# A change to a kernel

A Trainium2 kernel in Tile. Each change is traced through the code before it is run; then its result is given, and at the end why.

## The inputs

From the reference program:

~~~python
D_MODEL = 1024
BATCH = 1
SEQ = 256
DEPTH = 2
N_A = DEPTH // 2
N_B = DEPTH - N_A
MEM_LEN = 256
MEM_HEADS = 4
MEM_HEAD_DIM = D_MODEL // 8
MEM_WIDTH = MEM_HEADS * MEM_HEAD_DIM
CONV_DIM = D_MODEL
CONV_WIDTH = 3
FOX_HEADS = 8
FOX_HEAD_DIM = D_MODEL // FOX_HEADS
FOX_WIDTH = FOX_HEADS * FOX_HEAD_DIM
D_FF = ((8 * D_MODEL // 3 + 255) // 256) * 256
Q_BLOCK = 128
RMS_EPS = 1e-6
NEG_INF = float(np.finfo(np.float32).min)
DEPTH_2 = 1
N_DIFF_HEADS = 4
DIFF_HEAD_DIM = 64
DIFF_WIDTH = N_DIFF_HEADS * 2 * DIFF_HEAD_DIM
N_MLA_HEADS = 4
MLA_NOPE_DIM = 128
MLA_ROPE_DIM = 64
MLA_QK_DIM = MLA_NOPE_DIM + MLA_ROPE_DIM
MLA_V_DIM = 128
MLA_Q_RANK = 384
MLA_KV_RANK = 256
MLA_WIDTH = N_MLA_HEADS * MLA_V_DIM
MIX_WIDTH = DIFF_WIDTH + MLA_WIDTH
IN_WIDTH = 3 * DIFF_WIDTH + MLA_Q_RANK + MLA_KV_RANK + MLA_ROPE_DIM
IN_SPLITS = [DIFF_WIDTH, 2 * DIFF_WIDTH, 3 * DIFF_WIDTH,
             3 * DIFF_WIDTH + MLA_Q_RANK, 3 * DIFF_WIDTH + MLA_Q_RANK + MLA_KV_RANK]
def setup_inputs(seed=0):
    out = dict(first_inputs(seed))
    for name, value in second_inputs(seed + 1).items():
        if name != "x":
            out[name + "_2"] = value
    for name, value in third_inputs(seed + 2).items():
        if name != "x":
            out[name + "_3"] = value
    return out
def setup_inputs(seed=0):
    import zlib
    import numpy as np
    out = dict(_drawn_inputs(seed))
    spreads = {}
    factors = {'mem_norm': 7.947,
     'kv_norm': 4.986,
     'g_q_lat_2': 3.062,
     'rel_bias_3': 2.693,
     'norm_mix_w_3': 5.851,
     'norm_ffn_w_3': 12.444,
     'a_log_3': 3.061,
     'dt_bias_3': 8.0,
     'gdn_norm_w_3': 8.0,
     'q_norm_w_3': 8.0,
     'k_norm_w_3': 8.0,
     'router_b_3': 37.893,
     'b1_3': 23.916,
     'b2_3': 64.0}
    for name, (base, spread) in spreads.items():
        noise = np.random.default_rng([zlib.crc32(name.encode()), seed]).standard_normal(out[name].shape)
        drawn = base * np.exp(spread * noise) if base else spread * noise
        out[name] = __import__('jax').numpy.asarray(drawn.astype(out[name].dtype))
    for name, factor in factors.items():
        out[name] = (out[name] * factor).astype(out[name].dtype)
    return out
~~~

## The kernel

This version passes the check below. Parts that the changes do not touch are left out, as marked.

~~~python
import math
from contextlib import ExitStack, nullcontext
from itertools import chain
import numpy as np
import concourse.bacc as bacc
import concourse.bass as bass
import concourse.tile as tile
from concourse import mybir
from concourse.bass_utils import run_bass_kernel_spmd
F32 = mybir.dt.float32
F32R = mybir.dt.float32r
BF16 = mybir.dt.bfloat16
# ... lines 13 to 22 left out
UNIT = 1024
WAIT = 6
RAWS = 5
BIGS = 4
SMALLS = 64
# ... lines 28 to 40 left out
def cat(units):
    u = list(units)
    if len(u) % 2:
        u.append(np.zeros((128, UNIT), np.float32))
    return np.stack(u).reshape(-1, 2, 128, UNIT).transpose(0, 2, 1, 3).reshape(-1, 128, 2 * UNIT)
def chop(w):
    return w.reshape(-1, 128, w.shape[-1] // UNIT, UNIT).transpose(0, 2, 1, 3).reshape(-1, 128, UNIT)
def staggered(gu, dn):
    o = []
    for j in range(NF + 1):
        if j < NF:
            o += [gu[j][:, :UNIT], gu[j][:, UNIT:]]
# ... lines 53 to 55 left out
def modw(w):
    return cat(w.reshape(8, 128, 6, UNIT).transpose(2, 0, 1, 3).reshape(48, 128, UNIT))
# ... lines 58 to 68 left out
    o, at = {}, 0
# ... lines 70 to 74 left out
CM, CMW = offsets([("iota", 128), ("before", 128), ("twice", 128), ("expert", 1), ("tie", 1),
# ... lines 76 to 91 left out
    for qb, at, n in ((0, 0, 128), (1, 128, 256)):
# ... lines 93 to 117 left out
    same = p[:, None] // 64 == p[None, :] // 64
# ... lines 119 to 141 left out
def const_moe():
# ... lines 143 to 147 left out
    put("iota", p[None, :])
    put("before", p[:, None] < p[None, :])
    put("twice", p[None, :] % SMALLS)
# ... lines 151 to 153 left out
    put("base", np.where(np.arange(32) < BIGS, 128, SMALLS)[None, :])
# ... lines 155 to 301 left out
class Modulated(Norm):
# ... lines 303 to 307 left out
    def step(s, c):
        s.sums(c)
        s.net.nc.scalar.activation(s.xa[:, c], s.x[:, c], AF.Copy, scale=s.a[:, c:c + 1])
# ... lines 311 to 332 left out
    def statistics(s, after=None):
# ... lines 334 to 346 left out
class Net:
    def __init__(s, nc, tc, ctx, I, O):
        s.nc, s.tc, s.I, s.O = nc, tc, I, O
        E = ctx.enter_context
        s.cp = E(tc.tile_pool(name="cp", bufs=1))
        s.wp = E(tc.tile_pool(name="wp", bufs=1))
        s.xp = E(tc.tile_pool(name="xp", bufs=1))
# ... lines 354 to 387 left out
    def raw(s, ap):
        w = s.wp.tile([128, 2 * UNIT], F32, name="raw", tag="raw", bufs=RAWS)
# ... lines 390 to 393 left out
    def both(s, w):
        t = s.parted()
        for i in range(2):
            for j in range(2):
                c = slice(i * UNIT + j * UNIT // 2, i * UNIT + (j + 1) * UNIT // 2)
                s.split(t[0][:, c], t[1][:, c], w[:, c])
            yield tuple(z[:, i * UNIT:(i + 1) * UNIT] for z in t)
    def parted(s):
        return [s.hp.tile([128, 2 * UNIT], F32R, name=n, tag=n, bufs=PARTS) for n in ("whi", "wlo")]
    def split(s, hi, lo, x):
        a = s.nc.scalar.activation(hi, x, AF.Copy)
# ... lines 405 to 411 left out
    def xparts(s):
        return [s.xp.tile([128, 8, T + 2], F32R, name=n, tag="xg" + n[1], bufs=1) for n in ("xh", "xl")]
    def gain1(s, hi, lo, x, g, c):
        h = hi[:, c, :T]
        s.nc.scalar.activation(h, x[:, c], AF.Copy, scale=g[:, c:c + 1])
# ... lines 417 to 457 left out
    def tables(s, name, after=None):
# ... lines 459 to 465 left out
        return s.xp.tile([128, 8, T], F32, name="x", tag="x", bufs=2)
    def chunks(s, x):
        return [x[:, c] for c in range(8)]
    def ffn(s, nm, w, residual, start=None):
        nc = s.nc
        xg = nm.parts
        acc = s.acc()
        act = {}
        def up(j):
# ... lines 475 to 479 left out
            if j == 0 and start is None:
                s.projs([next(w), next(w)], xg, ps)
            else:
                for i in range(2):
                    s.projs([next(w)], xg, ps[i:i + 1])
# ... lines 485 to 490 left out
            (g, _), (u, _) = ps
# ... lines 492 to 532 left out
        def f(c, p):
            s.nc.vector.scalar_tensor_tensor(xn[:, c], p, 0.5, x[:, c], op0=ALU.mult, op1=ALU.add)
            then(c)
        return f
    def full_step(s, x, xn, then):
        def f(c, p):
            s.nc.vector.tensor_add(xn[:, c], p, x[:, c])
            then(c)
        return f
    def gated_step(s, x, gate, xn, then):
        def f(c, p):
            s.nc.vector.scalar_tensor_tensor(xn[:, c], p, gate[:, c:c + 1], x[:, c], op0=ALU.mult,
                                             op1=ALU.add)
            then(c)
        return f
    def projs(s, us, xg, ps):
        for k in range(8):
            ks = slice(k * 128, k * 128 + 128)
            for w, (p, first) in zip(us, ps):
                s.mm3(p, (w[0][:, ks], w[1][:, ks]), (xg[0][:, k], xg[1][:, k]), first and k == 0, k == 7)
    def proj(s, w, xg, p, first=True):
        s.projs([w], xg, [(p, first)])
# ... lines 555 to 573 left out
    def attend(s, h, logits, vs, out, scale=1.0, causal=True, rows=slice(0, 128), deep=2):
# ... lines 575 to 579 left out
        if causal:
            for qb in range(2):
                nc.vector.tensor_reduce(m[:, qb:qb + 1], lg[:, qb, :ns[qb]], axis=AX.X, op=ALU.max,
                                        negate=True)
        else:
            nc.vector.tensor_reduce(m[:, 0:2], lg, axis=AX.X, op=ALU.max, negate=True)
# ... lines 586 to 596 left out
    def weigh(s, h, e, vs, out, causal=True, rows=slice(0, 128), deep=2):
# ... lines 598 to 606 left out
        nc.scalar.activation(pT[:, 0], pt[:, 0], AF.Copy)
# ... lines 608 to 639 left out
        for at, m, k in ((0, 8, "mg"), (8, n - 8, "y")):
# ... lines 641 to 644 left out
    def memory_attention(s, w, xg, r, mk, mv, out):
        for h in range(4):
            p = s.bank("qmp", (128, 256))
            s.proj(next(w), xg, p)
# ... lines 649 to 656 left out
    def block1(s, x, following):
        nc, I = s.nc, s.I
# ... lines 659 to 677 left out
        def memory():
            ms = s.ap.tile([128, 8, T], F32, name="mem", tag="mem", bufs=1)
            for _ in range(WAIT):
# ... lines 681 to 693 left out
        xg, r = nm.parts, nm.rstd
        w = s.stream("wain")
        y = s.parts(12)
        def out(h, p):
            s.split(*y[8 + h], p)
        s.memory_attention(w, xg, r, mk, mv, out)
# ... lines 700 to 702 left out
        for c in range(8):
            p = s.bank("up", (128, 256))
            s.proj(next(w), xg, p)
# ... lines 706 to 708 left out
            s.proj(next(w), xg, p)
# ... lines 710 to 718 left out
            s.proj(next(w), xg, p)
# ... lines 720 to 765 left out
        xg, r = nm.parts, nm.rstd
        w = s.stream("wbq")
        y = s.parts(12)
        s.memory_attention(w, xg, r, mk, mv, out=lambda h, p: s.split(*y[8 + h], p))
# ... lines 770 to 772 left out
        for h in range(8):
            p = s.bank("qp", (128, 256))
            s.proj(next(w), xg, p)
# ... lines 776 to 795 left out
    def log1p_exp(s, z, w, tags=("B", "C", "D")):
        nc = s.nc
        e, t, q = (s.sp.tile(list(z.shape), F32, name=n, tag=g) for n, g in
                   zip(("l1e", "l1t", "l1q"), tags))
# ... lines 800 to 829 left out
    def modulation(s, name, bname):
# ... lines 831 to 833 left out
        for n in range(6):
            a = s.xp.tile([128, 1024], F32, name="macc", tag="macc", bufs=1)
            for k in range(8):
                if k % 2 == 0:
                    r = s.raw(s.I[name][n * 4 + k // 2])
                w = r[:, k % 2 * UNIT:(k % 2 + 1) * UNIT]
# ... lines 840 to 844 left out
                if k == 7:
                    for h in range(2):
# ... lines 847 to 851 left out
                        nc.vector.tensor_reduce(mod[:, ns], p, axis=AX.X, op=ALU.add)
# ... lines 853 to 868 left out
    def turned(s, w, nm, out, name):
# ... lines 870 to 874 left out
        s.nc.scalar.activation(out, p, AF.Copy)
    def latent(s, w, n, nm, gain, name):
        nc = s.nc
        t = s.ap.tile([128, n, T], F32, name=name, tag=name)
        ps = [s.bank("latp", (128, T + 2)) for _ in range(n)]
        s.projs([next(w) for _ in range(n)], nm.parts, [(p, True) for p in ps])
# ... lines 881 to 898 left out
    def block2(s, nm, following):
        nc, I = s.nc, s.I
# ... lines 901 to 933 left out
        for c in range(6):
# ... lines 935 to 939 left out
            if c < 4:
                nc.scalar.activation(qn[:, c], p, AF.Copy)
            else:
                t = s.sp.tile([128, T], F32, name="qr", tag="D")
                nc.scalar.activation(t, p, AF.Copy)
# ... lines 945 to 947 left out
        for h in range(4):
# ... lines 949 to 952 left out
            nc.scalar.activation(kn[:, h], p, AF.Copy)
# ... lines 954 to 967 left out
        at = (slice(0, 128), slice(128, 384))
        for h in range(4):
# ... lines 970 to 976 left out
            for i in range(2):
# ... lines 978 to 984 left out
                for qb in range(2):
# ... lines 986 to 988 left out
                    nc.vector.tensor_reduce(m[:, j:j + 1], l[:, at[qb]], axis=AX.X, op=ALU.max,
# ... lines 990 to 1001 left out
            def out(p, h=h):
                o = s.sp.tile([128, T], F32, name="do", tag="C")
                nc.vector.tensor_copy(o, p)
                r = s.rstd(o, 128, [o], name="dr")
                nc.vector.scalar_tensor_tensor(o, o, gd, r, op0=ALU.mult, op1=ALU.mult)
                s.split(*y[h], o)
# ... lines 1008 to 1032 left out
    def deltanet(s, w, nm, between):
# ... lines 1034 to 1044 left out
        early = [s.bank("cvp", (128, T + 2)) for _ in range(2)]
        s.projs([next(w) for _ in range(2)], nm.parts, [(a, True) for a in early])
# ... lines 1047 to 1067 left out
        same = s.c("same")
# ... lines 1069 to 1138 left out
        LT, S, TT, Y = (tile(n, (2, 4, 64)) for n in ("LT", "S", "TT", "Y"))
# ... lines 1140 to 1149 left out
        def diagonal(x, y):
            for i in range(2):
                nc.scalar.activation(x[half[i], :, half[i]], y[half[i]], AF.Copy)
# ... lines 1153 to 1157 left out
        for t in range(2):
            diagonal(SB[:, t], S[:, t])
            nc.scalar.activation(TT[:, t], quad("s1p", f"acc{t}", SB[:, t], lambda h: s.c("id64")),
                                 AF.Copy)
        for b in range(1, 5):
# ... lines 1163 to 1166 left out
            for t in range(2):
                p = quad("yp", f"acc{t}", BB[:, t], lambda h: TT[:, t, h])
                nc.scalar.activation(Y[:, t], p, AF.Copy)
# ... lines 1170 to 1181 left out
        nc.scalar.activation(Y[snd[0], :, :, a], p[snd[0]], AF.Copy)
# ... lines 1183 to 1186 left out
        nc.scalar.activation(S[fst[0], :, :, b], p[fst[0]], AF.Copy, scale=-1.0)
        nc.vector.tensor_scalar(S[fst[1], :, :, b], p[fst[1]], -1.0, None, op0=ALU.mult)
        for t in range(2):
# ... lines 1190 to 1192 left out
            for h in range(4):
                nc.scalar.activation(kd[:, t, h], p[:, h], AF.Copy, scale=dk[:, t, h:h + 1])
# ... lines 1195 to 1210 left out
        for h in range(4):
# ... lines 1212 to 1216 left out
            for t in range(2):
                nc.scalar.activation(R[:, t, h], p[:, t], AF.Copy, scale=beta[:, t, h:h + 1])
        s.tables(LN_EXP, sl)
        state = None
        for n in range(4):
# ... lines 1222 to 1224 left out
            if state is not None:
# ... lines 1226 to 1229 left out
                for h in range(4):
                    nc.scalar.activation(e[r, h], p[r, h], AF.Copy, scale=ebr[r, t, h:h + 1])
# ... lines 1232 to 1235 left out
            nc.scalar.activation(u[r, t], p[r], AF.Copy)
# ... lines 1237 to 1249 left out
            if state is not None:
# ... lines 1251 to 1253 left out
                for h in range(4):
                    nc.scalar.activation(o[r, t, h], p[r, h], AF.Copy, scale=eg[r, t, h:h + 1])
# ... lines 1256 to 1258 left out
            if state is None:
                nc.scalar.activation(o[r, t], p[r], AF.Copy)
# ... lines 1261 to 1270 left out
        for t, h in TH:
            nc.scalar.activation(o[:, t, h], o[:, t, h], AF.Copy, scale=f[:, t, h:h + 1])
# ... lines 1273 to 1285 left out
    def sparse_attention(s, w, nm):
# ... lines 1287 to 1291 left out
        rr = s.sp.tile([8, 512], F32, name="rr", tag="e", bufs=s.EB)
        nc.vector.tensor_copy(rr, p[0:8])
        rd = s.tc.dram_tile([8, 512], F32, name="rd")
        nc.scalar.dma_start(rd, rr)
# ... lines 1296 to 1372 left out
            def out(p, h=h):
                hs = slice((h % 2) * 64, (h % 2) * 64 + 64)
                s.split(hi[hs, h // 2], lo[hs, h // 2], p)
# ... lines 1376 to 1379 left out
        nc, I = s.nc, s.I
# ... lines 1381 to 1416 left out
    def moe(s, x, nm, ctx):
        nc, I = s.nc, s.I
        mm = nc.tensor.matmul
        mod = s.mods["wmod"]
        mp = ctx.enter_context(s.tc.tile_pool(name="mp", bufs=1))
        s.ps = ctx.enter_context(s.tc.tile_pool(name="pm", bufs=1, space=PSUM))
        s.sp = mp
        aux = lambda n, w: s.bank(n, w, "aux", 2)
# ... lines 1425 to 1440 left out
            nc.vector.max(m8[:, t], l[:, t])
        v4 = m8[:, :, 3:4].to_broadcast(list(W))
        nc.vector.tensor_tensor(gt, l, v4, op=ALU.is_gt)
        nc.vector.tensor_tensor(eq, l, v4, op=ALU.is_equal)
        nc.vector.tensor_reduce(sc[:, 0:2], gt, axis=AX.X, op=ALU.add)
        for t in range(2):
            nc.vector.tensor_tensor_scan(pre[:, t], ones[:, :32], eq[:, t], sc[:, t:t + 1],
                                         op0=ALU.mult, op1=ALU.add)
        nc.vector.scalar_tensor_tensor(eq, pre, 4.0, eq, op0=ALU.is_le, op1=ALU.mult)
        nc.vector.tensor_add(sel, gt, eq)
        sel4 = mp.tile([128, 2, 4, 32], F32, name="sel4", tag="GT", bufs=8)
        nc.vector.tensor_copy(sel4, sel[:, :, None, :].to_broadcast([128, 2, 4, 32]))
        cp = aux("cntp", (128, 64))
        for t in range(2):
            mm(cp[:, 0:32], ones[:, :128], sel[:, t], start=t == 0, stop=t == 1, skip_group_check=True)
        for t in range(2):
            mm(cp[:, 32:33], sel4[:, t].rearrange("p a b -> p (a b)"), ones[:, 0:1], start=t == 0,
               stop=t == 1, skip_group_check=True)
        sT = mp.tile([32, 256], F32, name="sT", tag="GT", bufs=8)
        tp = aux("selT", (128, 2, 128))
        for t in range(2):
            nc.tensor.transpose(tp[0:32, t], sel[:, t], ident)
        nc.scalar.activation(sT, tp[0:32].rearrange("p a b -> p (a b)"), AF.Copy)
        kr, kc, more, rank, perm = tl("kr", (128, 32)), tl("kc", (128, 1)), tl("more", (128, 32)), tl(
            "rank", (128, 1)), tl("perm", (128, 32))
        nc.vector.scalar_tensor_tensor(kc, cp[:, 32:33], 32.0, k_("tie"), op0=ALU.mult, op1=ALU.add)
        nc.vector.scalar_tensor_tensor(kr, cp[:, 0:32], 32.0, k_("ties"), op0=ALU.mult, op1=ALU.add)
        nc.vector.tensor_scalar(more, kr, kc, None, op0=ALU.is_gt)
        nc.vector.tensor_reduce(rank, more, axis=AX.X, op=ALU.add)
        nc.vector.tensor_scalar(perm, k_("iota")[:, 0:32], rank, None, op0=ALU.is_equal)
        pp = aux("ordp", (128, 3, 32))
        for t in range(2):
            mm(pp[:, t], sT[:, t * 128:t * 128 + 128], perm[0:32], start=True, stop=True)
        mm(pp[:, 2], k_("expert")[0:32].to_broadcast([32, 128]), perm[0:32], start=True, stop=True)
        sr = tl("sr")
        nc.vector.tensor_copy(sr, pp[:, 0:2])
        order = tl("order", (128, 32), mybir.dt.int32)
        nc.vector.tensor_copy(order, pp[:, 2])
        s.places(pos, sr, k_("before"))
        nm.finish()
        h = nm.xa
        hh = s.xp.tile([128, 2, 1024], F32R, name="hh", tag="xgh", bufs=1)
        hl = s.xp.tile([128, 2, 1024], F32R, name="hl", tag="x", bufs=2)
        for t in range(2):
            for i in range(2):
                p = aux("htp", (128, 4, 128))
                for k in range(4):
                    nc.tensor.transpose(p[:, k], h[:, 4 * i + k, t * 128:(t + 1) * 128], ident)
                cs = slice(i * 512, i * 512 + 512)
                s.split(hh[:, t, cs], hl[:, t, cs], p.rearrange("p a b -> p (a b)"))
        for t in range(2):
            nc.vector.tensor_scalar(sc[:, 2 + t:3 + t], m8[:, t, 0:1], -1.0, None, op0=ALU.mult)
            nc.scalar.activation(ex[:, t], l[:, t], AF.Exp, bias=sc[:, 2 + t:3 + t])
            nc.vector.scalar_tensor_tensor(gate[:, t], ex[:, t], 1.0, sel[:, t], op0=ALU.mult,
                                           op1=ALU.mult, accum_out=sc[:, 4 + t:5 + t])
        nc.vector.reciprocal(sc[:, 6:8], sc[:, 4:6])
        for t in range(2):
            nc.vector.tensor_scalar(gate[:, t], gate[:, t], sc[:, 6 + t:7 + t], None, op0=ALU.mult)
        p = aux("gatp", (128, 2, 128))
        for t in range(2):
            nc.tensor.transpose(p[0:32, t], gate[:, t], ident)
        gT = tl("gT", (32, 256))
        nc.vector.tensor_copy(gT, p[0:32].rearrange("p a b -> p (a b)"))
        p = aux("gater", W)
        for t in range(2):
            mm(p[:, t], gT[:, t * 128:t * 128 + 128], perm[0:32], start=True, stop=True)
        ghl = mp.tile([128, 2, 32, 2], F32R, name="ghl")
        nc.vector.tensor_copy(ghl[:, :, :, 0], p)
        nc.vector.tensor_sub(ghl[:, :, :, 1], p, ghl[:, :, :, 0].bitcast(F32))
        X, GT, GS, Y, A = {}, {}, {}, {}, {}
        def scatter(r, G):
            p = aux("gtp", (128, 512))
            q, g = p[:, 0:256], p[:, 256:258]
            for t in range(2):
                nc.tensor.transpose(q[:, t * 128:t * 128 + 128], G.bitcast(F32)[:, t], ident)
            for t in range(2):
                mm(g, G[:, t], ghl[:, t, r], start=t == 0, stop=t == 1, skip_group_check=True)
            GT[r] = mp.tile([128, 256], F32R, name="GT", tag="GT", bufs=8)
            GS[r] = mp.tile([128, 1], F32, name="gs", tag="gs", bufs=8)
            def out(r=r):
# ... lines 1521 to 1547 stand in the diff
        expert = {}
        def fetch(what, r, k):
            d, n = (I["wmoe1"], 8) if what == "up" else (I["wmoe2"], 4)
            if r == 0:
                return raw(d[k])
            if r not in expert:
                expert[r] = nc.values_load(order[0:1, r:r + 1], engines=(mybir.EngineType.SP,), min_val=0,
# ... lines 1555 to 1570 stand in the diff
            w = fetch(what, r, k)
            if not big(r) and k == 1:
                return True, (w,)
            t = s.parted()
            s.split(*t, w)
            return False, t
        def terms(r, x, plain, w):
            if big(r):
                return (x[0], w[0]), (x[0], w[1]), (x[1], w[0])
            return ((x.bitcast(F32), w[0]),) if plain else ((x, w[0]), (x, w[1]))
        steps = {}
        def at(r, slot, *fs):
            steps.setdefault((r + slot // 12, slot % 12), []).extend(fs)
        def run(r, slot):
            for f in steps.pop((r, slot), ()):
                f()
        def pair_of(step, r, slot, behind=2):
            at(r, slot, lambda: at(r, slot + behind, step()))
        P = {}
        def up(r):
            p = P[r] = s.bank("p1", (128, 2048), "up", 1)
            for k in range(8):
                x = tuple(z[:, k] for z in X[r]) if big(r) else X[r][:, k]
                ts = terms(r, x, *parts("up", r, k))
                for j, (xi, wi) in enumerate(ts):
                    for n in range(4):
                        ns = slice(n * 512, n * 512 + 512)
                        mm(p[:, ns], xi, wi[:, ns], start=k == 0 and j == 0, stop=False,
                           skip_group_check=True)
                    if j == 0:
                        run(r, k)
            for n in range(4):
                ns = slice(n * 512, n * 512 + 512)
                mm(p[:, ns], er[:, n // 2, r:r + 1].to_broadcast([128, 128]),
                   b1[:, n % 2 * 512:n % 2 * 512 + 512], start=False, stop=True, skip_group_check=True)
        def down(q, r, tag="p2"):
            a = A.pop(q)
            p = P[q] = s.bank("p2", (128, 1024), tag, 1)
            for u in range(4):
                t = parts("down", q, u)
                for i in range(2):
                    k = 2 * u + i
                    xk = tuple(z[:, k] for z in a) if big(q) else a[:, k]
                    ts = terms(q, xk, *t)
                    for j, (xi, wi) in enumerate(ts):
                        for n in range(2):
                            c = i * UNIT + n * 512
                            mm(p[:, n * 512:n * 512 + 512], xi, wi[:, c:c + 512], start=k == 0 and j == 0,
                               stop=k == 7 and j == len(ts) - 1, skip_group_check=True)
                    if i == j == 0:
                        run(r, 8 + u)
                run(r, 8 + u)
                yield
        def bound(b, g, u):
            nc.vector.tensor_scalar(b[:, 0:1024], g, 7.0, None, op0=ALU.min)
            nc.vector.tensor_scalar(b[:, 1024:2048], u, 7.0, -7.0, op0=ALU.min, op1=ALU.max)
        def silu(r):
            nc.scalar.activation(A[r][:, 0:1024], A[r][:, 0:1024], AF.Silu, scale=ALPHA)
        def gated(r):
            b = A[r]
            nc.vector.scalar_tensor_tensor(b[:, 1024:2048], b[:, 1024:2048], 1.0, b[:, 0:1024], op0=ALU.add,
                                           op1=ALU.mult)
        def take(r):
            p = P[r]
            if big(r) or r % 2 == 0:
                A[r] = mp.tile([128, 2048], F32, name="ml", tag="ml", bufs=1)
            if big(r):
                return bound(A[r], p[:, 0:1024], p[:, 1024:2048])
            own, other = halves(r)
            for ns in (slice(0, 1024), slice(1024, 2048)):
                nc.scalar.activation(A[r - r % 2][own, ns], p[other, ns], AF.Copy)
        def halves(r):
            h = 64 * (r % 2)
            return slice(h, h + 64), slice(64 - h, 128 - h)
        def fold(r, n):
            if big(r):
                return
            own, _ = halves(r)
            ns = slice(n * 1024, n * 1024 + 1024)
            b = A[r - r % 2][own, ns]
            nc.vector.tensor_add(b, b, P[r][own, ns])
        def activate(r):
            if not big(r):
                bound(A[r], A[r][:, 0:1024], A[r][:, 1024:2048])
        def turn(r):
            b = A[r]
            p = s.bank("atp", (128, 8, 128), "p2", 1)
            t = mp.tile([128, 8, 2, 128], F32R, name="tp", tag="tp", bufs=1)
            for k in range(8):
                nc.tensor.transpose(p[:, k], b[:, 1024 + k * 128:1152 + k * 128], ident)
            if big(r):
                hi, lo = A[r] = t[:, :, 0], t[:, :, 1]
            else:
                t5 = t.rearrange("p k a (b c) -> p k a b c", b=2)
                hi, lo = t5[:, :, :, 0], t5[:, :, :, 1]
                p = p.rearrange("p k (a c) -> p k a c", a=2)
                A[r], A[r + 1] = t[:, :, 0], t[:, :, 1]
            def out(n):
                ks = slice(4 * n, 4 * n + 4)
                nc.scalar.activation(hi[:, ks], p[:, ks], AF.Copy, scale=1.0 / ALPHA)
                nc.vector.scalar_tensor_tensor(lo[:, ks], p[:, ks], 1.0 / ALPHA, hi[:, ks].bitcast(F32),
                                               op0=ALU.mult, op1=ALU.subtract)
            return out
        def weigh(r, n):
            if n == 0:
                Y[r] = [mp.tile([128, 1024], F32R, name=a, tag=a, bufs=2) for a in ("yh", "yl")]
            yh, yl = Y[r]
            ns = slice(n * 512, n * 512 + 512)
            nc.scalar.activation(yh[:, ns], P[r][:, ns], AF.Copy, scale=GS[r])
            nc.vector.scalar_tensor_tensor(yl[:, ns], P[r][:, ns], GS[r], yh[:, ns].bitcast(F32),
                                           op0=ALU.mult, op1=ALU.subtract)
        g2 = lambda c: mod[:, 40 + c:41 + c]
        def back(p, c, rs, first=True, last=True):
            cs = slice(c * 128, c * 128 + 128)
            ts = [(Y[r][q][:, cs], GT[r]) for r in rs for q in range(2)]
            for i, (y, g) in enumerate(ts):
                mm(p, y, g, start=first and i == 0, stop=last and i == len(ts) - 1, skip_group_check=True)
        def combine(r, c2):
            p = aux("cbp", (128, 2, 256))
            for c in range(2):
# ... lines 1691 to 1700 stand in the diff
        er = mp.tile([128, 2, 32], F32R, name="er")
        for n in range(2):
            own, other = slice(64 * n, 64 * n + 64), slice(64 - 64 * n, 128 - 64 * n)
            nc.vector.tensor_copy(er[own, n, 0:BIGS], perm[own, 0:BIGS])
            nc.vector.tensor_scalar(er[own, n, BIGS:], perm[own, BIGS:], 0.5, None, op0=ALU.mult)
            nc.vector.tensor_scalar(er[other, n], perm[other], 0.0, None, op0=ALU.mult)
        acc = s.xp.tile([128, 8, T], F32, name="acc", tag="xgl", bufs=1)
        def bias1():
            s.tables(SILU, nc.scalar.activation(b1, b, AF.Copy))
            for rs in (slice(32, 64), slice(96, 128)):
                nc.vector.tensor_sub(b1[rs], b[rs], b1[rs].bitcast(F32))
        def bias2(c2):
            p = aux("b2p", (128, 2, 256))
            for c in range(2):
                cs = slice((2 * c2 + c) * 128, (2 * c2 + c) * 128 + 128)
                mm(p[:, c], b2[:, cs], gT, start=True, stop=True)
            nc.scalar.activation(acc[:, 2 * c2:2 * c2 + 2], p, AF.Copy)
        at(0, 3, bias1)
        n_over = s.most(mp, sr, k_("base"))
        for r in range(32):
            q = r - 1 if r < BIGS else r - 2
            d = {0: (), 1: (), BIGS: (BIGS - 2,), BIGS + 1: (), BIGS + 2: (BIGS - 1,)}.get(
                r, (r - 2,) if r < BIGS else (r - 3,))
            for z in d:
                at(r, 1, lambda z=z: weigh(z, 0))
                at(r, 2, lambda z=z: weigh(z, 1))
                if z % 2:
                    for c2 in range(4):
                        pair_of(lambda z=z, c2=c2: combine(z - 1, c2), r, 4 + c2, 1)
            t = r - 1 if r <= BIGS else r - 2 if r % 2 == 0 else -1
            if t >= 0:
                at(r, 0, lambda t=t: activate(t))
                at(r, 1, lambda t=t: silu(t))
                at(r, 2, lambda t=t: gated(t))
                def turned(t=t, r=r):
                    out = turn(t)
                    at(r, 6, lambda: out(0))
                    at(r, 7, lambda: out(1))
                at(r, 3, turned)
            if r != 0:
# ... lines 1741 to 1752 stand in the diff
                            pair_of(f, rr, k)
                at(*spots[0], begin)
        order_ = s.tc.manual_schedule(engines={mybir.EngineType.PE, mybir.EngineType.Activation,
                                               mybir.EngineType.DVE})
        with order_:
# ... lines 1758 to 1765 stand in the diff
                    for k in range(8, 12):
                        run(0, k)
                elif r < BIGS or r > BIGS + 1:
                    for _ in down(r - 1 if r < BIGS else r - 2, r):
                        pass
                elif r == BIGS:
                    half = down(BIGS - 1, r)
                    next(half)
                    next(half)
                    run(r, 10)
                    run(r, 11)
                else:
                    run(r, 8)
                    run(r, 9)
                    for _ in half:
                        pass
                    run(r, 10)
                    run(r, 11)
            activate(30)
            silu(30)
            weigh(29, 0)
            weigh(29, 1)
            gated(30)
            out = turn(30)
            for c2 in range(4):
                combine(28, c2)()
                if c2 % 2:
                    out(c2 // 2)
            for _ in down(30, 32):
                pass
            xr = mp.tile([128, 8, T], F32, name="xr", tag="ml", bufs=1)
            nc.scalar.dma_start(xr, xd)
            d = down(31, 33, "up")
            next(d)
            weigh(30, 0)
            next(d)
            weigh(30, 1)
            next(d)
            for c in range(8):
                nc.vector.scalar_tensor_tensor(acc[:, c], acc[:, c], g2(c), xr[:, c], op0=ALU.mult,
                                               op1=ALU.add)
            for _ in d:
                pass
            p = s.bank("cbl", (128, 4, 256), "p2", 1)
            ps = [p[:, 0:2], p[:, 2:4], aux("cbl", (128, 2, 256)), aux("cbl", (128, 2, 256))]
            for c in range(8):
                back(ps[c // 2][:, c % 2], c, (30,), c % 2 == 0, False)
            weigh(31, 0)
            weigh(31, 1)
            for c in range(8):
                back(ps[c // 2][:, c % 2], c, (31,), False)
                nc.vector.scalar_tensor_tensor(acc[:, c], ps[c // 2][:, c % 2], g2(c), acc[:, c],
                                               op0=ALU.mult, op1=ALU.add)
                if c % 2:
                    nc.sync.dma_start(s.O["out"][:, c - 1:c + 1], acc[:, c - 1:c + 1])
        s.overflow(mp, n_over, acc, sel, gate, more, k_("iota"), k_("before"), hh, hl, g2)
    def places(s, pos, sel, before):
        nc = s.nc
        mm = nc.tensor.matmul
        p = s.bank("posp", (128, 2, 32), "aux", 2)
        mm(p[:, 0], before, sel[:, 0], start=True, stop=True)
        mm(p[:, 1], before, sel[:, 1], start=True, stop=False)
        mm(p[:, 1], s.c("ones")[:, :128], sel[:, 0], start=False, stop=True)
        nc.vector.scalar_tensor_tensor(pos, p, 1.0, sel, op0=ALU.add, op1=ALU.mult)
        nc.vector.tensor_scalar(pos, pos, -1.0, None, op0=ALU.add)
    def most(s, mp, sel, base):
        nc = s.nc
        p = s.bank("cnt", (128, 32), "aux", 2)
        for t in range(2):
            nc.tensor.matmul(p, s.c("ones")[:, :128], sel[:, t], start=t == 0, stop=t == 1)
        over = mp.tile([128, 32], F32, name="over")
        nc.vector.tensor_sub(over, p, base)
        top = mp.tile([128, 1], F32, name="top")
        nc.vector.tensor_reduce(top, over, axis=AX.X, op=ALU.max)
        topi = mp.tile([128, 1], mybir.dt.int32, name="topi")
        nc.vector.tensor_scalar(topi, top, 0.0, None, op0=ALU.max)
        return nc.values_load(topi[0:1, 0:1], min_val=0, max_val=T)
    def overflow(s, mp, n, acc, sel, gate, more, iota, before, hh, hl, g2):
        nc = s.nc
        pgd = s.tc.dram_tile([32, 128, 4], F32, name="pgd")
        with s.tc.If(n > 0):
            pos = mp.tile([128, 2, 32], F32, name="poso", tag="ex")
            s.places(pos, sel, before)
            q = s.bank("below", (128, 32), "aux", 2)
            nc.tensor.matmul(q, s.c("ones")[0:32, :128], more[0:32], start=True, stop=True)
            base = mp.tile([128, 32], F32, name="baseo", tag="kr")
            nc.vector.tensor_scalar(base, q, 31.5 - BIGS, 128.0 - SMALLS, op0=ALU.is_gt, op1=ALU.mult)
            nc.vector.tensor_scalar(base, base, float(SMALLS), None, op0=ALU.add)
            pg = mp.tile([128, 32, 4], F32, name="pg", tag="tp", bufs=1)
            for t in range(2):
                nc.vector.tensor_sub(pg[:, :, t], pos[:, t], base)
                nc.vector.tensor_copy(pg[:, :, 2 + t], gate[:, t])
            nc.scalar.dma_start(pgd.rearrange("e p c -> p e c"), pg)
            s.past(mp, pgd, 0.0, acc, iota, hh, hl, g2)
        with s.tc.If(n > 128):
            s.past(mp, pgd, -128.0, acc, iota, hh, hl, g2)
    def past(s, mp, pgd, shift, acc, iota, hh, hl, g2):
        nc, I = s.nc, s.I
        mm = nc.tensor.matmul
        ident, ones = s.c("ident"), s.c("ones")
        aux = lambda n, w: s.bank(n, w, "aux", 2)
        with s.tc.For_i(0, 32) as e:
            c4 = mp.tile([128, 4], F32, name="c4", tag="gs", bufs=8)
            nc.sync.dma_start(c4, pgd[bass.ds(e, 1)].rearrange("e p c -> (e p) c"))
            G = mp.tile([128, 2, 128], F32, name="Go", tag="G", bufs=1)
            for t in range(2):
                nc.vector.tensor_scalar(c4[:, t:t + 1], c4[:, t:t + 1], shift, None, op0=ALU.add)
                nc.vector.tensor_scalar(G[:, t], iota, c4[:, t:t + 1], None, op0=ALU.is_equal)
            GT = mp.tile([128, 256], F32, name="GTo", tag="GT", bufs=8)
            q = aux("gto", (128, 2, 128))
            for t in range(2):
                nc.tensor.transpose(q[:, t], G[:, t], ident)
            nc.vector.tensor_copy(GT, q.rearrange("p a b -> p (a b)"))
            gs = mp.tile([128, 1], F32, name="gso", tag="gs", bufs=8)
            q = aux("gso", (128, 1))
# ... lines 1881 to 1887 stand in the diff
                for i, (src, t) in enumerate(((hh, 0), (hh, 1), (hl, 0), (hl, 1))):
                    mm(q, src[:, t, ks].bitcast(F32), G[:, t], start=i == 0, stop=i == 3)
                nc.vector.tensor_copy(xg[:, k], q)
            def product(x, w, width, tag, b=None):
                p = s.bank("po", (128, width), tag, 1)
                for u in range(4 * width // UNIT):
                    r = s.raw(w[bass.ds(e * (4 * width // UNIT) + u, 1)].rearrange("e p c -> (e p) c"))
                    for i in range(4):
                        k, m = divmod(2 * u + i // 2, width // UNIT)
                        c = m * UNIT + i % 2 * 512
                        mm(p[:, c:c + 512], x[:, k], r[:, i * 512:i * 512 + 512], start=k == 0,
                           stop=k == 7 and b is None, skip_group_check=True)
                for m in range(width // UNIT if b is not None else 0):
                    br = mp.tile([1, UNIT], F32, name="bo", tag="yh", bufs=2)
                    nc.sync.dma_start(br, b[bass.ds(e + 64 * m, 1)])
                    for i in range(2):
                        c = m * UNIT + i * 512
                        mm(p[:, c:c + 512], ones[0:1, :128], br[:, i * 512:i * 512 + 512], start=False,
                           stop=True, skip_group_check=True)
                return p
            p = product(xg, I["wmoe1"], 2048, "up", I["b1"])
            b = mp.tile([128, 1024], F32, name="blo", tag="ml", bufs=1)
            for i in range(2):
                ns = slice(i * 512, i * 512 + 512)
                a = mp.tile([128, 512], F32, name="ao", tag="yl", bufs=2)
                c = mp.tile([128, 512], F32, name="co", tag="yl", bufs=2)
                nc.vector.tensor_scalar(a, p[:, ns], 7.0, None, op0=ALU.min)
                nc.scalar.activation(c, a, AF.Sigmoid, scale=ALPHA)
                nc.vector.tensor_scalar(b[:, ns], p[:, 1024 + i * 512:1536 + i * 512], 7.0, -7.0, op0=ALU.min,
                                        op1=ALU.max)
                nc.vector.scalar_tensor_tensor(b[:, ns], b[:, ns], 1.0, a, op0=ALU.add, op1=ALU.mult)
                nc.vector.tensor_mul(b[:, ns], b[:, ns], c)
            bt = mp.tile([128, 8, 128], F32, name="bto", tag="tp", bufs=1)
            for k in range(8):
                q = aux("bto", (128, 128))
                nc.tensor.transpose(q, b[:, k * 128:(k + 1) * 128], ident)
                nc.vector.tensor_copy(bt[:, k], q)
            p = product(bt, I["wmoe2"], 1024, "p2")
            y = mp.tile([128, 1024], F32, name="yo", tag="yl", bufs=2)
            for i in range(2):
                nc.vector.tensor_scalar(y[:, i * 512:i * 512 + 512], p[:, i * 512:i * 512 + 512], gs, None,
                                        op0=ALU.mult)
            for c in range(8):
                q = aux("yo", (128, 256))
                mm(q, y[:, c * 128:(c + 1) * 128], GT, start=True, stop=True)
                nc.vector.scalar_tensor_tensor(acc[:, c], q, g2(c), acc[:, c], op0=ALU.mult, op1=ALU.add)
        nc.sync.dma_start(s.O["out"], acc)
def build(nc, tc, I, O):
    with ExitStack() as ctx:
        n = Net(nc, tc, ctx, I, O)
        n.tables(LN_EXP)
        x = n.new_x()
        cold = n.cp.tile([128, T], F32, name="cold", tag="rstd", bufs=2)
        nc.vector.memset(cold, 0.0)
        for _ in range(8):
            nc.tensor.matmul(n.bank("warm", (128, T)), cold[:, 0:128], cold, start=True, stop=True)
        n.head = n.wp.tile([128, 2 * UNIT], F32, name="raw", tag="raw", bufs=RAWS)
        for i in range(2):
            nc.sync.dma_start(x[:, 4 * i:4 * i + 4], I["xT"][:, 4 * i:4 * i + 4])
            u = slice(i * UNIT, i * UNIT + UNIT)
            nc.sync.dma_start(n.head[:, u], I["wf10"][0][:, u])
        n.const = n.cp.tile([128, COW], F32, name="const")
        nc.sync.dma_start(n.const, I["const"])
        n.prepare()
        n.side = chain(n.modulation("wada", "b_ada"), n.modulation("wmod", "mod_b"))
        with ExitStack() as c:
            n.pools(c)
            x, nm = n.block1(x, lambda x: Renormed(n, x, n.sm("final_norm"), n.sm("g_mix"),
                                                   n.mods["wada"], 0))
        with ExitStack() as c:
            n.pools(c)
            x, nm = n.block2(nm, lambda x: Renormed(n, x, n.sm("g_final"), n.sm("norm_mix"),
                                                    n.mods["wmod"], 0))
        with ExitStack() as c:
            n.pools(c, 3)
            x, nm = n.mixer3(nm)
        with ExitStack() as c:
            n.front.close()
            n.moe(x, nm, c)
def kernel(**inputs):
# ... lines 1968 to 1970 left out
    I = {k: nc.dram_tensor(k, v.shape, mybir.dt.from_np(v.dtype), kind="ExternalInput").ap()
         for k, v in L.items()}
# ... lines 1973 to 1979 left out
~~~

## The check

Each version is built for the chip and then run in the instruction-level simulator with its race detector on. The run must end, and the outputs must be finite and agree with the reference within bounds. A version can fail by a data race, a semaphore race, a deadlock, NaN or inf, wrong values, a read of memory that it has not written, or a refusal by the build. The simulator fills memory that was never written with NaN and refuses most reads of bytes that still belong to an earlier tile. Tile gives a tile its slot at its first write; tiles of one tag take their slots in the order in which the code first writes them, while other ready work may be reordered; a deadlock over slots is found when the kernel is built.

## Change 1, to the kernel above

~~~diff
--- before.py
+++ after.py
@@ -1521,27 +1521,24 @@
                 nc.scalar.activation(GT[r], q, AF.Copy)
                 nc.vector.tensor_reduce(GS[r], g, axis=AX.X, op=ALU.add)
             return out
-        def gather(r, n):
+        def gather(r):
+            n = 1 if r < BIGS else 2
             G = mp.tile([128, 2, n, 128], F32R, name="G", tag="G", bufs=1)
-            slots, w = ("iota", 128) if n == 2 else ("twice", SMALLS)
+            slots, w = ("iota", 128) if n == 1 else ("twice", SMALLS)
             for t in range(2):
                 for a in range(n):
                     nc.vector.tensor_scalar(G[:, t, a], k_(slots), pos[:, t, r + a:r + a + 1], None,
                                             op0=ALU.is_equal)
-            xg = [mp.tile([128, 8, 2, 128], F32R, name="gx", tag="gx", bufs=3) for _ in range(2)]
+            xg = mp.tile([128, 8, 2, 128], F32R, name="gx", tag="gx", bufs=2)
             for a in range(n):
-                X[r + a] = (xg[a][:, :, 0], xg[a][:, :, 1]) if n == 2 else xg[a // 2][:, :, a % 2]
+                X[r + a] = (xg[:, :, 0], xg[:, :, 1]) if n == 1 else xg[:, :, a]
             def chunk(k):
                 p = aux("gp", (128, n, 2, w))
                 for i, src in enumerate((hh, hl)):
                     for t in range(2):
                         mm(p[:, :, i], src[:, t, k * 128:(k + 1) * 128], G[:, t, :, 0:w], start=t == 0,
                            stop=t == 1)
-                def out():
-                    for a in range(2):
-                        q = p[:, a] if n == 2 else p[:, 2 * a:2 * a + 2].rearrange("p a b c -> p a (b c)")
-                        nc.scalar.activation(xg[a][:, k], q, AF.Copy)
-                return out
+                return lambda: nc.scalar.activation(xg[:, k], p.rearrange("p a b c -> p (a b c)"), AF.Copy)
             return [lambda k=k: chunk(k) for k in range(8)] + [lambda a=a: scatter(r + a, G[:, :, a])
                                                                for a in range(n)]
         big = lambda r: r < BIGS
@@ -1555,16 +1552,18 @@
                                            max_val=31)
             return raw(d[bass.ds(expert[r] * n + k, 1)].rearrange("e p c -> (e p) c"))
         def raw(ap):
-            s.turn = (s.turn + 1) % (RAWS + 2)
-            if s.turn > 1:
+            s.turn = (s.turn + 1) % (RAWS + 3)
+            if s.turn > 2:
                 return s.raw(ap)
-            if s.turn:
+            if s.turn == 2:
+                w = mp.tile([128, 2 * UNIT], F32, name="rawg", tag="rawg", bufs=1)
+            elif s.turn:
                 w = s.xp.tile([128, 2 * UNIT], F32, name="rawx", tag="x", bufs=2)
             else:
                 w = mp.tile([128, 2 * UNIT], F32, name="rawm", tag="rawm", bufs=1)
             nc.sync.dma_start(w, ap)
             return w
-        s.turn = 1
+        s.turn = 2
         def parts(what, r, k):
             if what == "up" and r == 0 and k < PARTS:
                 return False, s.first[k]
@@ -1691,10 +1690,10 @@
                 back(p[:, c], 2 * c2 + c, (r, r + 1))
             o = acc[:, 2 * c2:2 * c2 + 2]
             return lambda: nc.vector.tensor_add(o, o, p)
-        for f in gather(0, 2):
+        for f in gather(0):
             f()()
         b1 = mp.tile([128, 1024], F32R, name="b1")
-        b = mp.tile([128, 1024], F32, name="braw", tag="gx", bufs=3)
+        b = mp.tile([128, 1024], F32, name="braw", tag="ml", bufs=1)
         nc.scalar.dma_start(b, I["b1"])
         b2 = s.xp.tile([32, 1024], F32, name="b2", tag="macc", bufs=1)
         nc.scalar.dma_start(b2, I["b2"])
@@ -1741,12 +1740,12 @@
                 at(r, 9 if r == BIGS else 10, lambda r=r: take(r))
                 at(r, 9 if r == BIGS else 10, lambda r=r: fold(r, 0))
                 at(r, 9 if r == BIGS else 11, lambda r=r: fold(r, 1))
-            if r == 3 or r % 4 == 2 and BIGS < r < 30:
-                g = r + 1 if r == 3 else r + 2
-                spots = [(3, k) for k in range(12)] if r == 3 else (
+            if r < BIGS or r % 2 == 0 and r < 30:
+                g = r + 1 if r < BIGS else r + 2
+                spots = [(r, k) for k in range(12)] if r < BIGS else (
                     [(r, 8 + k) for k in range(4)] + [(r + 1, k) for k in range(8)])
                 def begin(g=g, spots=spots):
-                    for f, (rr, k) in zip(gather(g, 4), spots):
+                    for f, (rr, k) in zip(gather(g), spots):
                         if (rr, k) == spots[0]:
                             at(rr, k + 2, f())
                         else:
@@ -1758,8 +1757,6 @@
             for r in range(32):
                 up(r)
                 if r == 0:
-                    for f in gather(2, 2):
-                        f()()
                     for c2 in range(4):
                         bias2(c2)
                     take(0)
@@ -1881,7 +1878,7 @@
             for t in range(2):
                 mm(q, G[:, t], c4[:, 2 + t:3 + t], start=t == 0, stop=t == 1)
             nc.vector.tensor_copy(gs, q)
-            xg = mp.tile([128, 8, 128], F32, name="xo", tag="gx", bufs=3)
+            xg = mp.tile([128, 8, 128], F32, name="xo", tag="gx", bufs=2)
             for k in range(8):
                 q = aux("xo", (128, 128))
                 ks = slice(k * 128, k * 128 + 128)
~~~

### Trace

1. Hunks in order.
- `gather(r)`: n is 1 for r < BIGS (4), else 2. Tile G shrinks to [128,2,n,128], tag "G". A single `xg` [128,8,2,128] uses tag "gx", bufs 3 to 2. Each chunk uses 256 fp32 columns of an "aux" bank and is evacuated by one ScalarE copy.
- `raw`: period RAWS+3 = 8, new mp tag "rawg" (8 KiB), `s.turn` starts at 2.
- Prologue: `gather(0)` replaces `gather(0, 2)`; `braw` moves from tag "gx" to "ml".
- Schedule: gathers start at r = 0..3 and at every even r from 4 to 28.
- Main loop: the immediate `gather(2, 2)` at r == 0 is gone, with its `f()()` calls.
- Overflow path: `xo` takes "gx" with bufs=2.

2. Gather coverage. `g = r + 1 if r < BIGS else r + 2`. r = 0, 1, 2 give g = 1, 2, 3 (n=1); r = 3 gives 4, 5; r = 4 gives 6, 7; r = 28 gives 30, 31. With `gather(0)` every X[0..31] is made once. The returned lists hold 9 or 10 functions against 12 spots, so zip drops none.

3. Layout of X. For n=1, p is (128,1,2,128): flat index i*128+c lands in xg[:,k,i], which matches `(xg[:, :, 0], xg[:, :, 1])`. For n=2, p is (128,2,2,64): flat index a*128+i*64+c lands in xg[:,k,a], hi 64 then lo 64, as the old n=4 form gave. The copy's input is [128,256] and its output [128,2,128]. Both hold 256 elements per partition, but the printed code usually gives both sides one shape. Whether the builder compares shapes is not shown; the Trainium skill does not say. This stays open as a small risk.

4. Accumulation bits. In one chunk, i=0 runs start, stop, then i=1 runs start in the same bank. That start clears the bits only, and group i=0 is already complete, so its data remain. The skill page "PSUM — Partial Sum Buffer" states that `first_mm` clears bits and not data. Values hold.

5. Slots of "gx". gather(0) takes A and gather(1) B. gather(2), first written at (1,2), takes A after `up(0)`. gather(3) takes B after `up(1)`. gather(4) takes A after `up(2)`, and gather(6), first written in r = 4, takes B after `up(3)`. gather(8), in r = 6, takes A after `up(5)`. Two buffers suffice.

6. Raw rotation and space. `s.turn` goes 3,4,5,6,7 (five `s.raw`), then 0 rawm, 1 rawx, 2 rawg. The first call still goes to `s.raw`. Space: gx loses 8 KiB, rawg adds 8 KiB, and G falls from 4 to 2 KiB, so there is no growth.

7. `braw` in "ml". It is loaded by DMA before the loop and read by `bias1` at (0,3), then `take(0)` writes A[0] in the same tag. All reads precede that write in program order on ScalarE and VectorE, so the slot frees. Any "ml" use in the lines left out cannot be checked.

8. GT, bufs=8. The gather lead is now shorter: around r = 6 the live entries are 2..7, six tiles. `at(r, 0..)` carries no GT write before its scatter. No shortage.

9. "aux" banks, bufs=2, at r = 0. Question: what is still pending when `bias2` runs? The `if r < BIGS ...` block stands at loop level, outside `if r != 0:`, so `at(0, 0, begin)` is registered. `up(0)` calls `run(r, k)` for k = 0..7. At slot 0, `begin` runs gather(1), runs chunk 0 and puts its out at slot 2. `pair_of` places chunk k at slot k and its out at slot k+2.
- Slot 1: chunk 1, out at 3.
- Slot 3: chunk 3 comes ahead of out 1 in the list. Chunk 3 on PE waits for out 1 on ScalarE, and out 1 waits only on chunk 1. The other ScalarE work there, `bias1`, needs only b. This resolves.
- Slot 6: chunk 6, out at 8. Slot 7: chunk 7, out at 9.

When `up(0)` ends, chunks 6 and 7 hold both "aux" banks and neither reader has been issued.

10. What follows in the code: `for c2 in range(4): bias2(c2)`, then `take(0)`, and only then `for k in range(8, 12): run(0, k)`. `bias2(0)` takes `p = aux("b2p", (128, 2, 256))`. Its first matmul needs an "aux" slot, and tiles of a tag get slots in the order of first writes. The slot comes free only after chunk 6's reader, the ScalarE copy at slot 8. `bias2(0)` then issues `nc.scalar.activation(acc[:, 2 * c2:2 * c2 + 2], p, AF.Copy)`, which waits for that matmul.

11. Can the slot-8 copy overtake? The loop runs in `manual_schedule(engines={PE, Activation, DVE})`, so ScalarE keeps the written order: bias2 copy first, chunk-6 out later. The cycle is: bias2 matmul waits for the aux slot; the slot waits for out 6; out 6 stands behind the bias2 copy on ScalarE; that copy waits for the bias2 matmul. Out 7 (slot 9) is behind it too, so the second bank does not help. The skill page "PSUM — Partial Sum Buffer" calls the ScalarE queue strict FIFO, so the chip would not break the cycle either.

12. Did the earlier version have this? There the removed lines ran `f()()`, each chunk with its copy at once, after `up(0)`, and no gather was spread over r = 0. Both banks were free at `bias2`. The new schedule leaves exactly two unread tiles there.

13. Remaining places. At r = 3, combine's aux readers are VectorE adds, and chunk copies on ScalarE do not sit behind a reader needing a new aux tile. At r = 4 and 5, chunk outs spill to (5,0) and (5,1), which `up(5)` runs. For even r ≥ 6, combines occupy slots 4..8 and chunks start at 8, as in the old r = 6. No second cycle is seen.

14. Weighing. The aux cycle at r = 0 does not depend on timing and should be found when slots are assigned in the build. The only rival is a shape refusal of the flat copy, which is possible but unsupported. The forecast is a deadlock over the "aux" slots.

Verdict before the run: it deadlocks (chance of passing: 4 in 100).

### Result

The version deadlocked.

~~~text
DeadlockException: Deadlock detected!
Tile rawm_20923 (needed by I-20924, InstDMACopy from kernel.py::1564) is waiting for a slot of tag 'rawm' (without tag= or offset=, a tile's tag is its name) of pool 'mp' (bufs=1); all of that tag's slots are held by rawm_20708.
Tile rawx_20949 (needed by I-20950, InstDMACopy from kernel.py::1564) is waiting for a slot of tag 'x' of pool 'xp' (bufs=2); all of that tag's slots are held by hl_20334, rawx_20735.
Tile rawg_20968 (needed by I-20969, InstDMACopy from kernel.py::1564) is waiting for a slot of tag 'rawg' (without tag= or offset=, a tile's tag is its name) of pool 'mp' (bufs=1); all of that tag's slots are held by rawg_20759.
Tile raw_20991 (needed by I-20992, InstDMACopy from kernel.py::390) is waiting for a slot of tag 'raw' (without tag= or offset=, a tile's tag is its name) of pool 'wp' (bufs=5); all of that tag's slots are held by raw_20784, raw_20818, raw_20842, raw_20866, raw_20892.
Tile b2p_20667 (needed by I-20668, InstMatmult from kernel.py::1715) is waiting for a slot of tag 'aux' of pool 'pm' (bufs=2); all of that tag's slots are held by gp_20625, gp_20649.
If the tiles on a line above must be live at the same time, raise bufs= for their tag or give some of them another tag.
  line 1971, in kernel: with tile.TileContext(nc) as tc:
~~~

## Trying a fix

Steps 9 to 11 found this fault. The `aux` line is its message: `b2p_20667` waits at line 1715 while `gp_20625` and `gp_20649`, the tiles of chunks 6 and 7, hold both slots. The `rawm`, `rawx`, `rawg` and `raw` lines are loads waiting behind that stop.

~~~diff
--- before.py
+++ after.py
@@ -1758,9 +1758,9 @@
                 up(r)
                 if r == 0:
-                    for c2 in range(4):
-                        bias2(c2)
                     take(0)
                     for k in range(8, 12):
                         run(0, k)
+                    for c2 in range(4):
+                        bias2(c2)
                 elif r < BIGS or r > BIGS + 1:
                     for _ in down(r - 1 if r < BIGS else r - 2, r):
~~~

Slots 8 and 9 now issue the copies of chunks 6 and 7, and slot 10 reads the scatter tile, so no reader is left unissued when `bias2` asks for `aux`. Each `bias2` copy follows its own matmuls, and `acc` is first added to at r = 3. No tile grows. The risk is a second fault that this one hid, in the `aux` order at r = 3 to 6 or in values; a recount of those slots shows no cycle. Chance of passing: 85 in 100.

The patched version passed the check.

The run confirms that once `run(0, 8)` to `run(0, 11)` stand before `bias2`, the build finds an order and the check passes; the patched version was not run on a chip. The patch cures the fault for the check and keeps every part of the change. It gives up only the place of `bias2` directly after `up(0)`: its matmuls now follow those of `scatter(1)`, and its copies follow the chunk and scatter copies on ScalarE.

## Why change 1 failed

The deciding rule has three parts: "aux" has two slots, a slot is free only after its tile's last reader, and `manual_schedule` keeps PE, Activation and DVE in written order. Before the change `f()()` issued each copy directly after its chunk, so `bias2` never met a tile whose reader was still to be written.

On a chip. The build stops while the instructions are being ordered, so no program exists and nothing reaches a chip.

The trace in hindsight. The forecast was right, and steps 9 to 11 decided it. Step 12 correctly names what protected the earlier version.

The patched version keeps the flat-to-[128,2,128] copy and `braw` in "ml", so it settles the doubt on shapes in step 3 and, for this check, the one on left-out uses of "ml" in step 7. Step 13's claim of no second cycle also stands, since that version builds.

To carry over. When work with a delayed reader is spread over the slots of a manually ordered loop, count the tiles of each tag still unread at every break in the slot sequence. Compare that count with `bufs` before any code there takes the same tag and puts its own reader, or anything else that waits for the new tile, ahead of those readers on an engine kept in order.
